# A change to a kernel

A Trainium2 kernel in raw Bass. Each change is traced through the code before it is run; then its result is given, and at the end why.

## The inputs

From the reference program:

~~~python
D_MODEL = 2048
BATCH = 1
SEQ = 256
DEPTH = 2
HEAD_DIM = 128
N_HEADS = D_MODEL // HEAD_DIM
N_SB_HEADS = N_HEADS // 2
N_FOX_HEADS = N_HEADS - N_SB_HEADS
Q_BLOCK = 128
POOL_WINDOWS = (2, 4, 8, 16)
N_POOL_GROUPS = len(POOL_WINDOWS)
POOL_GROUP = D_MODEL // N_POOL_GROUPS
D_FF = ((int(8 * D_MODEL / 3) + 255) // 256) * 256
CONV_WIDTH = 3
N_MOD = 6
EPS = 1e-6
N_ATTN_LAYERS = (DEPTH + 1) // 2
N_POOL_LAYERS = DEPTH // 2
kernel_name = "stickbreak_fox_pool_convffn_adaln"
_drawn_inputs = setup_inputs
def setup_inputs(seed: int = 0) -> dict:
    key = jax.random.key(seed)
    ks = jax.random.split(key, 16)
    n = jax.random.normal
    D, F2 = D_MODEL, 2 * D_FF
    return {
        "x": n(ks[0], (BATCH, SEQ, D), jnp.float32),
        "c": n(ks[1], (BATCH, D), jnp.float32),
        "w_mod": n(ks[2], (DEPTH, D, N_MOD * D), jnp.float32) * (0.5 * D ** -0.5),
        "b_mod": n(ks[3], (DEPTH, N_MOD * D), jnp.float32) * 0.02,
        "norm_gain": 1.0 + 0.1 * n(ks[4], (DEPTH, 2, D), jnp.float32),
        "w_attn_in": n(ks[5], (N_ATTN_LAYERS, D, 3 * D + N_FOX_HEADS), jnp.float32) * D ** -0.5,
        "b_forget": jax.random.uniform(ks[6], (N_ATTN_LAYERS, N_FOX_HEADS), jnp.float32, 1.0, 4.0),
        "w_attn_out": n(ks[7], (N_ATTN_LAYERS, D, D), jnp.float32) * D ** -0.5,
        "w_pool": n(ks[8], (N_POOL_LAYERS, N_POOL_GROUPS, POOL_GROUP, POOL_GROUP), jnp.float32) * POOL_GROUP ** -0.5,
        "pool_scale": 1.0 + 0.1 * n(ks[9], (N_POOL_LAYERS, D), jnp.float32),
        "w_up": n(ks[10], (DEPTH, D, F2), jnp.float32) * D ** -0.5,
        "conv_w": n(ks[11], (DEPTH, CONV_WIDTH, F2), jnp.float32) * CONV_WIDTH ** -0.5,
        "conv_b": n(ks[12], (DEPTH, F2), jnp.float32) * 0.02,
        "w_down": n(ks[13], (DEPTH, D_FF, D), jnp.float32) * D_FF ** -0.5,
        "final_gain": 1.0 + 0.1 * n(ks[14], (D,), jnp.float32),
    }
def setup_inputs(seed=0):
    import zlib
    import numpy as np
    out = dict(_drawn_inputs(seed))
    spreads = {}
    factors = {'conv_b': 7.199}
    for name, (base, spread) in spreads.items():
        noise = np.random.default_rng([zlib.crc32(name.encode()), seed]).standard_normal(out[name].shape)
        drawn = base * np.exp(spread * noise) if base else spread * noise
        out[name] = __import__('jax').numpy.asarray(drawn.astype(out[name].dtype))
    for name, factor in factors.items():
        out[name] = (out[name] * factor).astype(out[name].dtype)
    return out
~~~

## The kernel

This version passes the check below. Parts that the changes do not touch are left out, as marked.

~~~python
from contextlib import ExitStack
import concourse.bass as bass
from concourse import mybir
ALU = mybir.AluOpType
ACT = mybir.ActivationFunctionType
F32 = mybir.dt.float32
F32R = mybir.dt.float32r
AX_X = mybir.AxisListType.X
P = 128
NEG = -1.0e30
EPS = 1e-6
ds = bass.ds
def decoder_trunk(nc, x, c, w_mod, b_mod, norm_gain, w_attn_in, b_forget, w_attn_out, w_pool,
                  pool_scale, w_up, conv_w, conv_b, w_down, final_gain, out):
    _, SEQ, D = x.shape
    LAYERS = w_mod.shape[0]
# ... lines 17 to 20 left out
    QT = SEQ // P
    KT = D // P
# ... lines 23 to 28 left out
    UNIT_K, UNIT_N = 4, 512
    Q_QKV, Q_OUT, Q_UP, Q_DOWN = 12, 4, 2 * FT // 4, FT // 4
    QUAD_OUT = Q_QKV
    QUAD_FFN = [Q_QKV + Q_OUT, Q_QKV + Q_OUT + Q_UP + Q_DOWN + 1]
# ... lines 33 to 38 left out
    G_OUT = Q_QKV
    G_FFN = [G_OUT + 4, G_OUT + 4 + 2 * 11 + 12 + 4]
    G_POOL = G_FFN[1] - 4
    CHUNKS = w_mod.shape[2] // 512
    SH1, SC1, G1, SH2, SC2, G2 = [16 * n for n in range(6)]
    with ExitStack() as ctx:
        def sb(name, shape, dt=F32):
            return ctx.enter_context(nc.sbuf_tensor(name, shape, dt))
# ... lines 47 to 54 stand in the diff
        early = nc.alloc_sbuf_tensor_at("early", [P, 8, 2, 512], F32, offset=g_at)
        held1 = nc.alloc_sbuf_tensor_at("held1", [P, 12 * SEQ], F32, offset=g_at + 4 * 4 * SEQ)
        held0 = nc.alloc_sbuf_tensor_at("held0", [P, 12 * SEQ], F32, offset=g_at + 4 * 20 * SEQ)
        raw = sb("raw", [P, 4, UNIT_K * UNIT_N])
        w_hi = sb("w_hi", [P, 4, 2, UNIT_N], F32R)
        w_lo = sb("w_lo", [P, 4, 2, UNIT_N], F32R)
        mraw = sb("mraw", [P, 4, 2, 512])
        macc = sb("macc", [P, 2, 2, 512])
        prm = sb("prm", [P, 11 * P])
        mods = sb("mods", [P, LAYERS * 96])
        amul = sb("amul", [P, 2 * LAYERS, KT])
# ... lines 66 to 68 left out
        nrm = sb("nrm", [P, 2 * LAYERS + 1, 4, QT])
        scrap = sb("scrap", [P, 1])
        ident = sb("ident", [P, P])
        ones = sb("ones", [P, P])
# ... lines 73 to 79 left out
        work = sb("work", [P, 6144])
# ... lines 81 to 86 left out
        ps = ctx.enter_context(nc.psum_tensor("ps", [P, 8, 512], F32))
# ... lines 88 to 91 left out
        qT = work[:, 1024:2048].rearrange("p (h t) -> p h t", h=4)
        vv = work[:, 2048:3072].rearrange("p (a n) -> p a n", a=QT)
# ... lines 94 to 97 left out
        K_OF, Q_OF, V_OF = (kT, k1, kT, k3), (qT, q1, qT, qT), (vv, v1, vv, vv)
        att = work[:, 3072:3072 + 8 * 384].rearrange("p (b n) -> p b n", b=8)
        ya = work[:, 0:1024].rearrange("p (t n) -> p t n", t=4)
        yg = work[:, 1024:2048].rearrange("p (t n) -> p t n", t=4)
# ... lines 102 to 107 stand in the diff
        grow_mlp = work[:, 4096:6144]
        o_tok = raw[:, 0:2, :]
        CWcol = lambda l, i: (3 + 3 * l + i) * P
        CBcol = lambda l: (9 + l) * P
        GAIN, PSC, FGAIN = 16, 80, 96
        def mod_slot(c_all, j):
            if isinstance(c_all, int) and c_all < 2 and j >= 4:
# ... lines 115 to 122 left out
        def mod_landing(c_all, j):
# ... lines 124 to 130 left out
            elif j % 4:
                return mod_landed[j % 4], 32 * c_all + 16 * (j // 4) - 112
            return mod_landed[j % 4], 32 * c_all + 16 * (j // 4) - 16
        def bank_tile(g2, t):
            return ps[:, 2 * g2 + t // 2, (t % 2) * 256:(t % 2) * 256 + 256]
        def pool_bank(gr, a):
            return ps[:, 4 + 2 * (gr % 2) + a, :]
# ... lines 138 to 145 stand in the diff
        s_wf = sem("wf_landed")
        raw_landed = [sem(f"raw_landed{n}") for n in range(4)]
        mod_landed = [sem(f"mod_landed{n}") for n in range(4)]
        early_landed = [sem(f"early_landed{n}") for n in range(8)]
# ... lines 150 to 158 left out
        lo_ready = sem("lo_ready")
        sub_used = sem("sub_used")
        bank0_free = sem("bank0_free")
        bank1_free = sem("bank1_free")
# ... lines 163 to 166 left out
        mod_ready = sem("mod_ready")
# ... lines 168 to 181 left out
        hlo_ready = sem("hlo_ready")
# ... lines 183 to 196 left out
        att_free = sem("att_free")
        o_done = sem("o_done")
        o_hi = sem("o_hi")
# ... lines 200 to 205 stand in the diff
        glo_ready = sem("glo_ready")
        pool_y = sem("pool_y")
        pool_res = sem("pool_res")
        y_ready = sem("y_ready")
# ... lines 210 to 249 left out
        def split_at(q, j):
            u = 4 * q + j
            if isinstance(u, int) and u < START:
                n = 3 * (u // 6) + u % 6 - 3
                return 2 * n, 2 * n
            return 8 * q + 2 * j - H0, 2 * j
# ... lines 256 to 300 left out
        for g0, n in BLOCKS:
# ... lines 302 to 325 left out
        def _(sp):
            def rows(v):
                return v.rearrange("(r p) -> r p", p=P)
            sp.dma_start(prow[0:KT, 0:P], rows(c[0])).then_inc(s_c, 16)
# ... lines 330 to 402 left out
            for b in range(8):
                k0, a = 4 * (b // 2), b % 2
# ... lines 405 to 507 left out
        def _(pe):
            mm = nc.tensor.matmul
            def sub(q, j, h, k, last_half, first, act_hi, act_lo, g2):
                low, s0 = split_at(q, j)
                pe.wait_ge(lo_ready, low + h + 1)
                s = (s0 + h) % 4
                for kk in range(2):
                    for t in range(4):
                        o = bank_tile(g2, t)
                        wh, wl = (w[:, s, kk, t * P:(t + 1) * P] for w in (w_hi, w_lo))
# ... lines 518 to 522 left out
                i.then_inc(sub_used, 1)
            def unit(q, j, k0, first, last, act_hi, act_lo, g2, h_need=None, sum_of=None):
                for h in range(2):
                    if h_need is not None:
                        pe.wait_ge(hlo_ready, h_need + k0 + 2 * h + 2)
                    if h and sum_of is not None:
                        mod_sum(sum_of, 0, 0)
                    sub(q, j, h, k0 + 2 * h, last and h == 1, first and h == 0, act_hi, act_lo, g2)
            def unit_tok(q, j, k0, first, last, act_hi, act_lo, g2, h_need=None):
                for h in range(2):
                    if h_need is not None:
                        pe.wait_ge(hlo_ready, h_need + k0 + 2 * h + 2)
                    low, s0 = split_at(q, j)
                    pe.wait_ge(lo_ready, low + h + 1)
                    s = (s0 + h) % 4
                    for kk in range(2):
                        k = k0 + 2 * h + kk
                        for a in range(QT):
                            o = ps[:, 2 * g2 + a, :]
                            ah, al = (w[:, k, a * P:(a + 1) * P] for w in (act_hi, act_lo))
                            st = first and h == 0 and kk == 0
                            sp_ = last and h == 1 and kk == 1
                            mm(o, ah, w_hi[:, s, kk, :], start=st, stop=False)
# ... lines 546 to 551 stand in the diff
                pe.wait_ge(raw_landed[j], 16 * (pos // 4 + 1))
                for kk in range(UNIT_K):
                    k = 4 * ks + kk
                    pe.wait_ge(t_ready, k + 1)
                    st, sp_ = part_first(pos) and kk == 0, part_last(pos) and kk == 3
                    w = raw[:, j, UNIT_N * kk:UNIT_N * kk + UNIT_N]
                    if kind == "v":
                        for a in range(QT):
                            i = mm(ps[:, 2 * slot + a, :], xnT[:, k, a * P:(a + 1) * P], w, start=st, stop=sp_)
# ... lines 561 to 564 left out
                    if kk % 2:
                        i.then_inc(sub_used, 1)
            def group_slot_free(g):
                pe.wait_ge(bank0_free, g - 1)
                pe.wait_ge(bank1_free, g - 1)
            def mod_sum(c_all, a, o_written):
                pe.wait_ge(mod_added, c_all + 1)
                if not (isinstance(c_all, int) and c_all == 0):
                    pe.wait_ge(mod_ready, c_all)
                if o_written:
                    pe.wait_ge(o_lo, o_written)
                for t in range(4):
# ... lines 577 to 586 stand in the diff
                    if bank in GATE_BANKS[nth][:cg]:
                        pe.wait_ge(gate_ready, 4 * nth + 1)
                    for t in range(4):
                        i = mm(ps[:, bank, t * P:(t + 1) * P], col(4 * cg + t).to_broadcast([P, P]), ident[:, :],
                               start=True, stop=True)
                    i.then_inc(gate_fill, 1)
            def transposes(n, c):
                pe.wait_ge(xn_dve, 4 * n + c - 3)
# ... lines 595 to 601 stand in the diff
                elif n == 1 and c == 2:
                    pe.wait_ge(mod_ready, CH_MLP)
                elif n == 3 and c == 1:
                    pe.wait_ge(pool_res, 8)
                for p in range(2):
                    for t in range(2):
                        for a in range(QT):
                            i = nc.tensor.transpose(ps[:, T_BANKS[n][c][p], (2 * t + a) * P:(2 * t + a + 1) * P],
# ... lines 610 to 614 left out
            nc.tensor.transpose(ps[:, 7, 0:KT], prow[0:KT, 0:P], ident[0:KT, 0:KT]).then_inc(c_t, 1)
# ... lines 616 to 635 left out
            def scores(n):
                pe.wait_ge(bank1_free, max(3 * (n // 4) + 2, 6))
# ... lines 638 to 654 left out
            def suffix_sums(n):
# ... lines 656 to 660 left out
                mm(z[:, 256:384], negtri[:, :], spn[:, 256:384], start=False, stop=True,
                   skip_group_check=True).then_inc(cum_done, 1)
# ... lines 663 to 670 left out
            def head_out(n, mods_written):
# ... lines 672 to 680 left out
                pe.wait_ge(mod_ready, mods_written)
                pe.wait_ge(bank1_free, max(3 * (n // 4) + 3, 6))
# ... lines 683 to 685 left out
                mm(out_bank(n)[:, P:256], vb, w[:, 256:384], start=False, stop=True).then_inc(o_done, 1)
# ... lines 687 to 695 left out
            def forget_sums():
# ... lines 697 to 699 left out
                mm(ps[:, 6, NF:2 * NF], tri[:, :], nls[:, 1, :], start=False, stop=True).then_inc(f_done, 1)
            def attention_steps(pos):
# ... lines 702 to 712 left out
                if mod_sum_at(pos) is not None:
                    ch = mod_sum_at(pos)
# ... lines 715 to 724 left out
            def start_unit(pos):
                if pos in (3, 4, 5, 9, 10, 11, 15, 16, 17):
                    pe.wait_ge(part_out, 2 * (3 * (pos // 6) + pos % 6 - 3) + 2)
                elif pos > 20:
                    pe.wait_ge(bank0_free, pos - 20)
                    pe.wait_ge(bank1_free, pos - 20)
# ... lines 731 to 735 left out
                else:
                    unit(pos // 4, pos % 4, 4 * ks, part_first(pos), part_last(pos), h_hi, h_lo, "kq".index(kind),
                         h_need=0, sum_of=2 * ks + 3 if pos % 6 == 4 and ks < 3 else None)
# ... lines 739 to 750 left out
            for n, (cg, ks) in enumerate(OUT_UNITS):
                pos = 48 + n
                if n == 6:
                    pe.wait_ge(mod_ready, 12)
# ... lines 755 to 758 left out
                if ks == 0:
                    group_slot_free(G_OUT + cg)
                pe.wait_ge(o_lo, 4 * (ks + 1))
                unit_tok(QUAD_OUT + n // 4, n % 4, 4 * ks, ks == 0, ks == 3, g_hi, g_lo, cg % 2)
            group_slot_free(G_OUT + 5)
            transposes(1, 0)
            transposes(1, 1)
            def mlp(l):
                q, g, nm = QUAD_FFN[l], G_FFN[l], 2 * l + 1
                ch = 44
                gi = 11 * l
# ... lines 770 to 776 stand in the diff
                    last_block = n == 3
                    def up_pair(i):
                        first = isinstance(i, int) and i == g0 == 0
                        for half in range(2):
# ... lines 781 to 795 stand in the diff
                    else:
                        with pe.Fori(0, n) as i:
# ... lines 798 to 803 stand in the diff
                                group_slot_free(g + 2 * i + half)
# ... lines 805 to 811 stand in the diff
                        for cg in range(4):
                            group_slot_free(g + cg)
                            for ks in range(3):
# ... lines 815 to 821 stand in the diff
            pe.wait_ge(mod_ready, 44)
            gate_rows(1, lambda k: gps[:, k:k + 1])
            group_slot_free(G_POOL + 1)
            transposes(2, 0)
            transposes(2, 1)
            def pool_project(gr):
                group_slot_free(G_POOL + gr)
                unit_tok(QUAD_POOL, gr, 4 * gr, True, True, h_hi, h_lo, gr % 2, h_need=2 * KT)
            def pool_tokens(gr):
                pe.wait_ge(bank0_free, G_POOL + gr + 1)
                pe.wait_ge(bank1_free, G_POOL + gr + 1)
                pe.wait_ge(t_ready, 2 * KT + 12 + 4 * (gr % 2))
# ... lines 834 to 838 left out
                mm(pool_bank(gr, 1), pmat[:, gr, 2 * P:3 * P], z1, start=False, stop=True).then_inc(pool_y, 1)
# ... lines 840 to 849 left out
            pool_tokens(3)
            group_slot_free(G_POOL + 5)
            transposes(3, 0)
# ... lines 853 to 858 stand in the diff
            def A(o, i, f, **kw):
                return nc.scalar.activation(o, i, f, **kw)
            def split(q, j):
                act.wait_ge(raw_landed[j % 4], 16 * (q + j // 4 + 1))
                for h in range(2):
                    if slots_used(q, j, h) is not None:
                        act.wait_ge(sub_used, slots_used(q, j, h))
                    A(w_hi[:, (split_at(q, j)[1] + h) % 4, :, :],
                      raw[:, j % 4, h * 1024:(h + 1) * 1024].rearrange("p (k n) -> p k n", k=2),
                      ACT.Copy).then_inc(hi_ready, 1)
            def first_products(c_all, a, red):
# ... lines 870 to 872 left out
                for kk in range(2):
                    A(macc[:, a, kk, :], mraw[:, 0, kk, :], ACT.Copy,
                      scale=cond[:, kk:kk + 1]).then_inc(mod_first, 1)
# ... lines 876 to 885 left out
            def root(n):
                act.wait_ge(ms_ready, n + 1)
                A(nrm[:, n, 2, :], nrm[:, n, 1, :], ACT.Sqrt).then_inc(rt_ready, 1)
            def sqrt_table():
                A(scrap[:, :], ones[:, 0:1], ACT.Sqrt)
            def gate_copy(nth, cg):
                row = grow_out if nth == 0 else grow_mlp
                act.wait_ge(gate_fill, 4 * nth + cg + 1)
                A(row[:, 512 * cg:512 * cg + 512], ps[:, GATE_BANKS[nth][cg], :], ACT.Copy).then_inc(gate_ready, 1)
            def normalized(n, c):
                if c >= 2:
                    act.wait_ge(x_t, 8 * n + 2 * c - 2)
                A(xn[:, c % 2, 1, :], x_tok[:, 1, 512 * c:512 * c + 512], ACT.Copy,
                  scale=nrm[:, n, 3, 1:2]).then_inc(xn_act, 1)
            def modulate(n, tiles=range(KT)):
                for t in tiles:
                    act.wait_ge(t_ready, n * KT + t + 1)
                    A(h_hi[:, t, :], tmpn[:, t % 4, :] if n else xnT[:, t, :], ACT.Copy).then_inc(hhi_ready, 1)
            act.wait_ge(c_t, 1)
            A(cond[:, :], ps[:, 7, 0:KT], ACT.Silu).then_inc(cond_s, 1)
# ... lines 906 to 918 left out
            for a in range(QT):
                act.wait_ge(sq_ready, 8)
                A(xn_first[:, a, :], x_tok[:, a, :], ACT.Copy, scale=nrm[:, 0, 3, a:a + 1]).then_inc(xn0_ready, 1)
            for b in range(8):
                act.wait_ge(x_t, b + 1)
                A(xnT[:, 2 * b:2 * b + 2, :].rearrange("p a n -> p (a n)"), ps[:, b % 4, :],
                  ACT.Copy).then_inc(x_copied, 1)
            def part_copy(pos):
                hg, kind, ks = qkv_unit(pos)
                dst, at = (held0, held1)[hg], 1024 * "kqv".index(kind)
                act.wait_ge(sub_used, 2 * pos + 2)
# ... lines 930 to 948 left out
            def softplus_tail(n):
# ... lines 950 to 953 left out
                A(L, z, ACT.Abs).then_inc(sb_act, 1)
                act.wait_ge(sb_act, 2 * n + 1)
                A(L, L, ACT.Exp, scale=-1.0).then_inc(sb_act, 1)
                act.wait_ge(sb_act, 2 * n + 2)
                A(L, L, ACT.Ln, bias=1.0).then_inc(l_ready, 1)
# ... lines 959 to 971 left out
            def stick_weights(n):
                act.wait_ge(att_free, ALLOC[("z", n)] + 1)
                A(weights_buf(n), weights_buf(n), ACT.Exp).then_inc(w_ready, 1)
            def head_hi(n):
                act.wait_ge(o_done, n + 1)
                A(g_hi[:, n, :], out_bank(n), ACT.Copy).then_inc(o_hi, 1)
            def attention_steps(pos):
                if pos == 22:
                    act.wait_ge(f_dve, 1)
                    A(fg[:, 1], fg[:, 0], ACT.Abs).then_inc(f_act, 1)
                    act.wait_ge(f_act, 1)
                    A(fg[:, 2], fg[:, 1], ACT.Exp, scale=-1.0).then_inc(f_act, 1)
                    act.wait_ge(f_act, 2)
                    A(fg[:, 3], fg[:, 2], ACT.Ln, bias=1.0).then_inc(f_act, 1)
# ... lines 986 to 996 left out
            for pos in range(POS0, 64):
# ... lines 998 to 1010 left out
                if g is not None:
                    hg, kind, _ks = qkv_unit(pos)
                    dst = {"k": K_OF, "q": Q_OF, "v": V_OF}[kind][hg].rearrange("p a b -> p (a b)")
                    act.wait_ge(sub_used, 2 * pos + 2)
# ... lines 1015 to 1024 left out
            def boundary(n, gates, second, third):
# ... lines 1026 to 1048 left out
                if third is None:
                    pool_evict(1)
                modulate(n, range(12, KT))
            def pool_evict(u):
                if u < 3:
                    split(QUAD_POOL + (u + 2) // 4, (u + 2) % 4)
                act.wait_ge(sub_used, 8 * QUAD_POOL + 2 * u + 2)
                if u >= 2:
                    act.wait_ge(pool_y, u - 1)
# ... lines 1058 to 1068 stand in the diff
                q, g, gi = QUAD_FFN[l], G_FFN[l], 11 * l
                ch = 44
                def chunk_first(quad, j):
# ... lines 1072 to 1074 left out
                for g0, n in BLOCKS:
                    def up_pair(i):
                        for half in range(2):
                            for ks in range(4):
                                j = 4 * half + ks
                                first = isinstance(i, int) and i == g0 == 0
                                if first and j == 1:
                                    split(q + 2 * i, j + 2)
                                if l == 0:
                                    chunk_first(q + 2 * i, j)
                                elif g0 == 0 and j == 1:
# ... lines 1086 to 1097 stand in the diff
                            A(g_hi[:, ds(4 * i + 2 * b, 2), :], yg[:, 2 * b:2 * b + 2, :],
                              ACT.Copy).then_inc(ghi_ready, 1)
                    if l == 0:
                        for i in range(n):
                            up_pair(i)
                    else:
                        if g0 == 0:
                            up_pair(0)
                        with act.Fori(int(g0 == 0), n) as i:
# ... lines 1107 to 1136 left out
        def _(dve):
            V = nc.vector
# ... lines 1139 to 1143 left out
            def split(q, j, halves=(0, 1)):
                for h in halves:
                    high, s0 = split_at(q, j)
                    dve.wait_ge(hi_ready, high + h + 1)
                    if slots_used(q, j, h) is not None:
                        dve.wait_ge(sub_used, slots_used(q, j, h))
                    s = (s0 + h) % 4
                    V.tensor_tensor(w_lo[:, s, :, :],
                                    raw[:, j % 4, h * 1024:(h + 1) * 1024].rearrange("p (k n) -> p k n", k=2),
                                    w_hi[:, s, :, :].bitcast(F32), ALU.subtract).then_inc(lo_ready, 1)
            def piece(c_all, j, a):
                if j:
                    dve.wait_ge(*mod_landing(c_all, j))
                    for kk in range(2):
                        k = 2 * j + kk
                        if j == 1:
                            dve.wait_ge(mod_first, 2 * c_all + kk + 1)
                        else:
                            dve.wait_ge(mod_acc, 14 * c_all + k - 3)
                        V.scalar_tensor_tensor(macc[:, a, kk, :], mod_slot(c_all, j)[:, kk, :], cond[:, k:k + 1],
                                               macc[:, a, kk, :], ALU.mult, ALU.add).then_inc(mod_acc, 1)
                if j == 7:
                    dve.wait_ge(mod_acc, 14 * c_all + 14)
                    V.tensor_tensor(macc[:, a, 0, :], macc[:, a, 0, :], macc[:, a, 1, :],
                                    ALU.add).then_inc(mod_added, 1)
            def mod_bias(c_all, l, c_l):
                dve.wait_ge(mod_red, c_all + 1)
                V.tensor_tensor(mods[:, ds(4 * c_l + 96 * l, 4)], ps[:, 7, 256:260],
                                prm[:, ds(P * (1 + l) + 4 * c_l, 4)], ALU.add).then_inc(mod_ready, 1)
            def gate_row(c_all):
# ... lines 1174 to 1180 stand in the diff
                step(V.reduce_sum(nrm[:, n, 0, :], ssq[:, n, :, :], AX_X))
                V.tensor_scalar(nrm[:, n, 1, :], nrm[:, n, 0, :], 1.0 / D, EPS, ALU.mult, ALU.add).then_inc(ms_ready, 1)
            def norm_rstd(n):
                dve.wait_ge(rt_ready, n + 1)
                V.reciprocal(nrm[:, n, 3, :], nrm[:, n, 2, :]).then_inc(rn_ready, 1)
                dve.wait_ge(rn_ready, n + 1)
            def norm_gain_vec(n, k0=0, k1=KT):
                l, m = n // 2, n % 2
                dve.wait_ge(mod_ready, k1 // 2 if n == 0 else 24 * l + (20 if m else 8))
# ... lines 1190 to 1193 left out
            def normalized(n, c):
                if c >= 2:
                    dve.wait_ge(x_t, 8 * n + 2 * c - 2)
                V.tensor_scalar(xn[:, c % 2, 0, :], x_tok[:, 0, 512 * c:512 * c + 512], nrm[:, n, 3, 0:1], None,
                                ALU.mult).then_inc(xn_dve, 1)
            def shift_at(n):
                return 96 * (n // 2) + (SH2 if n % 2 else SH1)
            def scaled(n, t):
                if n == 0:
                    dve.wait_ge(x_copied, t // 2 + 1)
                    src, dst = xnT[:, t, :], xnT[:, t, :]
                else:
                    dve.wait_ge(x_t, 8 * n + t // 2 + 1)
                    src = ps[:, T_BANKS[n][t // 4][t % 4 // 2], (t % 2) * 256:(t % 2) * 256 + 256]
                    dst = tmpn[:, t % 4, :]
                    if t >= 4:
                        dve.wait_ge(hhi_ready, n * KT + t - 3)
                        dve.wait_ge(hlo_ready, n * KT + t - 3)
                V.tensor_scalar(dst, src, amul[:, n, t:t + 1], mods[:, shift_at(n) + t:shift_at(n) + t + 1],
                                ALU.mult, ALU.add).then_inc(t_ready, 1)
            def h_rest(n, t):
                dve.wait_ge(t_ready, n * KT + t + 1)
                dve.wait_ge(hhi_ready, n * KT + t + 1)
                V.tensor_tensor(h_lo[:, t, :], tmpn[:, t % 4, :] if n else xnT[:, t, :],
                                h_hi[:, t, :].bitcast(F32), ALU.subtract).then_inc(hlo_ready, 1)
# ... lines 1219 to 1224 left out
            def residual(g, used, slot, row, col, gates, before):
                dve.wait_ge(sub_used, used)
                dve.wait_ge(gate_ready, gates)
                if before is not None:
                    dve.wait_ge(x_done, before)
                for a in range(QT):
                    V.tensor_tensor(gated[:, a, :], ps[:, 2 * slot + a, :], row[:, ds(col, 512)],
                                    ALU.mult).then_inc((bank0_free, bank1_free)[a], 1)
                for a in range(QT):
                    dve.wait_ge((bank0_free, bank1_free)[a], g + 1)
                    V.tensor_tensor(x_tok[:, a, ds(col, 512)], x_tok[:, a, ds(col, 512)], gated[:, a, :],
                                    ALU.add).then_inc(x_done, 1)
            def part_add(pos):
                hg, kind, ks = qkv_unit(pos)
                slot = "kqv".index(kind)
                kept = (held0, held1)[hg][:, 1024 * slot:1024 * slot + 1024]
                dst = work[:, 1024 * slot:1024 * slot + 1024] if pos > 20 else kept
                dve.wait_ge(sub_used, 2 * pos + 2)
                if pos > 20:
                    dve.wait_ge(hhi_ready, KT)
                for b in range(2):
                    done = part_out if pos < 18 else (bank0_free, bank1_free)[b]
                    V.scalar_tensor_tensor(dst[:, 512 * b:512 * b + 512], ps[:, 2 * slot + b, :],
                                           SCALE if kind == "q" else 1.0, kept[:, 512 * b:512 * b + 512],
                                           ALU.mult, ALU.add).then_inc(done, 1)
# ... lines 1250 to 1252 left out
            for ch in range(8):
                first = 6 * (ch // 2 - 1)
# ... lines 1255 to 1281 left out
            def stick_softplus(n):
# ... lines 1283 to 1287 left out
                V.tensor_tensor(spn, spn, keep[:, :], ALU.mult).then_inc(sp_ready, 1)
            def stick_exponent(n):
# ... lines 1290 to 1292 left out
                V.scalar_tensor_tensor(weights_buf(n), att_bank(("z", n)), 0.0, drop[:, :],
                                       ALU.min, ALU.add).then_inc(att_free, 1)
            def softmax_bias(n):
# ... lines 1296 to 1302 left out
                V.tensor_tensor(pb, att_bank(("z", n)), dropf[:, :], ALU.add).then_inc(att_free, 1)
# ... lines 1304 to 1309 left out
            def softmax_rsum(n):
                f = n - NSB
                dve.wait_ge(p_exp, 2 * f + 2)
                V.reciprocal(fst[:, 4, f, :], fst[:, 3, f, :]).then_inc(rsum_ready, 1)
            def take_flipped(n):
                dve.wait_ge(cum_done, n + 1)
                dve.wait_ge(o_done, max(n - 3, NSB))
                V.tensor_copy(weights_buf(n), att_bank(("c", n))).then_inc(att_free, 1)
# ... lines 1318 to 1321 left out
            def attention_steps(pos):
# ... lines 1323 to 1329 left out
                if pos == 23:
                    dve.wait_ge(f_act, 3)
                    V.scalar_tensor_tensor(nls[:, :, :], fg[:, 0], 0.0, fg[:, 3],
                                           ALU.max, ALU.add).then_inc(f_dve, 1)
# ... lines 1334 to 1358 left out
            for pos in range(POS0, 64):
# ... lines 1360 to 1364 left out
                for ch, j in mod_at(pos):
                    piece(ch, j, (ch + 1) % 2)
# ... lines 1367 to 1371 left out
                n = pos - 48
                if n == 15:
                    norm_gain_vec(1)
# ... lines 1375 to 1380 stand in the diff
                    for tap, sh in ((1, 1), (0, 2)):
                        for t in (2 * b, 2 * b + 1):
# ... lines 1383 to 1394 stand in the diff
                gates, before = 4 * l + 4, 32 * l + 8
                def chunk_pieces(quad, j):
                    for c, p in MLP_AT[mlp_step(quad, j)] if l == 0 else ():
                        piece(c, p, (c + 1) % 2)
                def chunk_bias(quad, j):
                    c = MLP_SUM.get(mlp_step(quad, j)) if l == 0 else None
                    if c is not None and c < 24:
                        gate_row(c)
                    elif c is not None:
                        mod_bias(c, c // CHUNKS, c % CHUNKS)
                for g0, n in BLOCKS:
                    last_block = n == 3
                    def up_pair(i):
                        for half in range(2):
                            for ks in range(4):
                                j = 4 * half + ks
                                first = isinstance(i, int) and i == g0 == 0
                                if first and j == 1:
# ... lines 1413 to 1415 left out
                                elif g0 == 0 and j in (1, 2, 5, 6):
                                    p0 = 2 * (1, 2, 5, 6).index(j)
                                    for p in (p0, p0 + 1):
                                        piece(i + ch, p, 0)
                                if not (first and j < 2):
# ... lines 1421 to 1432 stand in the diff
                            dve.wait_ge(ghi_ready, 2 * i + (2 * (gi + g0) + b + 1))
# ... lines 1434 to 1441 stand in the diff
                    else:
                        with dve.Fori(0, n) as i:
                            up_pair(i)
                    q += 2 * n
                    g += 2 * n
                    if g0 == 0:
                        dve.wait_ge(mod_ready, 24 * (l + 1))
                    if not last_block:
                        for i in range(2):
                            for j in range(8):
                                chunk_pieces(q + 2 * i, j)
# ... lines 1453 to 1459 stand in the diff
                        before += 8
                    else:
                        for u in range(12):
                            chunk_pieces(q, u)
                            if l == 0 and u == 8:
                                dve.wait_ge(mod_ready, 24 + 12)
                                V.tensor_tensor(gps[:, :], mods[:, 96 + G1:96 + G1 + KT], prm[:, PSC:PSC + KT],
                                                ALU.mult).then_inc(gps_ready, 1)
                                norm_gain_vec(2)
                            if u < 11 and 4 * q + u + 2 < UNITS:
                                split(q + (u + 2) // 4, (u + 2) % 4)
# ... lines 1471 to 1477 stand in the diff
                normalized(n, 0)
                normalized(n, 1)
                modulate(n, range(0, 4))
# ... lines 1481 to 1484 left out
                if third is not None:
# ... lines 1486 to 1492 left out
            def pool_evict(u):
                if u < 3:
                    split(QUAD_POOL + (u + 2) // 4, (u + 2) % 4)
                dve.wait_ge(sub_used, 8 * QUAD_POOL + 2 * u + 2)
# ... lines 1497 to 1500 left out
                V.tensor_copy(zs[:, u % 2, 1, :], ps[:, 2 * (u % 2) + 1, :]).then_inc(bank1_free, 1)
# ... lines 1502 to 1505 left out
            def pool_residual(gr):
# ... lines 1507 to 1509 left out
                for a in range(QT):
                    V.tensor_tensor(gated[:, a, :], pool_bank(gr, a), grow_mlp[:, 512 * gr:512 * gr + 512],
                                    ALU.mult).then_inc(pool_res, 1)
                for a in range(QT):
                    dve.wait_ge(pool_res, 2 * gr + a + 1)
                    V.tensor_tensor(x_tok[:, a, 512 * gr:512 * gr + 512], x_tok[:, a, 512 * gr:512 * gr + 512],
                                    gated[:, a, :], ALU.add).then_inc(x_done, 1)
# ... lines 1517 to 1526 left out
            norm_rstd(4)
            for b in range(8):
                cg, a = b // 2, b % 2
# ... lines 1530 to 1536 stand in the diff
    import numpy as np
    import concourse.bacc as bacc
    from concourse import mybir as mb
# ... lines 1540 to 1551 left out
~~~

## The check

Each version is built for the chip and then run in the instruction-level simulator with its race detector on. The run must end, and the outputs must be finite and agree with the reference within bounds. A version can fail by a data race, a semaphore race, a deadlock, NaN or inf, wrong values, a read of memory that it has not written, or a refusal by the build. The simulator fills memory that was never written with NaN and refuses most reads of bytes that still belong to an earlier tile. The race detector takes semaphore waits and drains, with what follows from them, as order. Queue order serves between TensorE's matmuls and transposes, except in the row-tile case below; on another engine it does not order a compute instruction's write after an earlier compute instruction's read, whatever the distance. It also counts as data races, when nothing orders them, two engines on one PSUM bank and 32-partition quadrant, reads included; two matmuls from different row tiles of one tiling mode into one bank and quadrant; and two Pool instructions in which different Q7 cores both read or both write the same 16 partitions, the cores being counted from each operand's start partition. A wait on an engine's compute instruction covers its earlier compute instructions. Most reads of SBUF or PSUM bytes last written under another tensor's name are refused, padding included.

## Change 1, to the kernel above

~~~diff
--- before.py
+++ after.py
@@ -47,8 +47,8 @@
         def sem(name):
             return ctx.enter_context(nc.semaphore(name))
         x_tok = sb("x_tok", [P, QT, D])
-        h_hi = sb("h_hi", [P, KT, SEQ], F32R)
-        h_lo = sb("h_lo", [P, KT, SEQ], F32R)
+        h_both = sb("h_both", [P, 2, KT, SEQ], F32R)
+        h_hi, h_lo = h_both[:, 0], h_both[:, 1]
         g_at = nc.sbuf_base
         g_hi = sb("g_hi", [P, 16, SEQ], F32R)
         g_lo = sb("g_lo", [P, 16, SEQ], F32R)
@@ -102,6 +102,7 @@
         zs = work[:, 0:2048].rearrange("p (b a n) -> p b a n", b=2, a=QT)
         xn = work[:, 0:2048].rearrange("p (s a n) -> p s a n", s=2, a=QT)
         tmpn = work[:, 2048:3072].rearrange("p (t n) -> p t n", t=4)
+        wide = work[:, 2048:3072].rearrange("p (t n) -> p t n", t=4)
         junk = work[:, 2048:3072].rearrange("p (a n) -> p a n", a=QT)
         gated = work[:, 3072:4096].rearrange("p (a n) -> p a n", a=QT)
         grow_out = work[:, 0:2048]
@@ -138,8 +139,8 @@
         ROWS = [112, 96, 96] + [FT2] * 8
         XD = [0, 0, 24, 32, 56]
         T_BANKS = {1: ((2, 3), (4, 5), (6, 7), (2, 3)), 2: ((4, 5), (6, 7), (4, 5), (6, 7)),
-                   3: ((2, 3), (4, 5), (6, 7), (2, 3))}
-        GATE_BANKS = {0: (4, 5, 6, 4), 1: (4, 5, 6, 7), 2: (4, 5, 6, 7)}
+                   3: ((4, 5), (6, 7), (4, 5), (6, 7))}
+        GATE_BANKS = {0: (4, 5, 6, 4), 1: (4, 5, 6, 7), 2: (0, 1, 2, 3)}
         s_c = sem("c_landed")
         s_prm = sem("prm_landed")
         s_x = sem("x_landed")
@@ -200,6 +201,9 @@
         o_lo = sem("o_lo")
         conv_act = sem("conv_act")
         conv_tap = sem("conv_tap")
+        wide_copied = sem("wide_copied")
+        taps0_done = sem("taps0_done")
+        taps1_done = sem("taps1_done")
         silu_done = sem("silu_done")
         gg_ready = sem("gg_ready")
         ghi_ready = sem("ghi_ready")
@@ -546,6 +550,24 @@
                             mm(o, ah, w_lo[:, s, kk, :], start=False, stop=False)
                             i = mm(o, al, w_hi[:, s, kk, :], start=False, stop=sp_)
                     i.then_inc(sub_used, 1)
+            def unit_wide(q, j, k0, first, last, slot, h_need, gate_chunk=None):
+                for h in range(2):
+                    pe.wait_ge(hlo_ready, h_need + k0 + 2 * h + 2)
+                    if h and gate_chunk is not None:
+                        gate_sum(gate_chunk, 0, 3)
+                    low, s0 = split_at(q, j)
+                    pe.wait_ge(lo_ready, low + h + 1)
+                    s = (s0 + h) % 4
+                    for kk in range(2):
+                        k = k0 + 2 * h + kk
+                        for t in range(4):
+                            wh, wl = (w[:, s, kk, t * P:(t + 1) * P] for w in (w_hi, w_lo))
+                            o = ps[:, 4 * slot + t, :]
+                            mm(o.rearrange("p (c n) -> p c n", c=2), wh, h_both[:, :, k, :],
+                               start=first and h == 0 and kk == 0, stop=False, skip_group_check=True)
+                            i = mm(o[:, 0:SEQ], wl, h_hi[:, k, :], start=False, stop=last and h == 1 and kk == 1,
+                                   skip_group_check=True)
+                    i.then_inc(sub_used, 1)
             def unit_raw(pos):
                 hg, kind, ks = qkv_unit(pos)
                 slot, j = "kqv".index(kind), pos % 4
@@ -577,10 +599,10 @@
                     i = mm(ps[:, 7, 256 + t:257 + t], macc[:, a, 0, t * P:(t + 1) * P], ones[:, 0:1],
                            start=True, stop=True)
                 i.then_inc(mod_red, 1)
-            def gate_sum(c_all, a):
+            def gate_sum(c_all, a, bank):
                 pe.wait_ge(mod_added, c_all + 1)
                 pe.wait_ge(mod_ready, c_all)
-                mm(ps[:, (4, 5, 6, 4)[c_all % 4], :], ones[:, :], macc[:, a, 0, :],
+                mm(ps[:, bank, :], ones[:, :], macc[:, a, 0, :],
                    start=True, stop=True).then_inc(mod_red, 1)
             def gate_rows(nth, col):
                 for cg, bank in enumerate(GATE_BANKS[nth]):
@@ -595,7 +617,7 @@
                 pe.wait_ge(xn_act, 4 * n + c - 3)
                 if n == 2 and c < 2:
                     pe.wait_ge(gate_ready, 2 * n + 2 * c + 2)
-                elif n == 2:
+                elif n == 2 or n == 3 and c >= 2:
                     pe.wait_ge(t_ready, n * KT + 4 * c - 4)
                 elif c == 3:
                     pe.wait_ge(t_ready, n * KT + 4)
@@ -770,7 +792,7 @@
                 def chunk_sum(quad, j):
                     c = MLP_SUM.get(mlp_step(quad, j)) if l == 0 else None
                     if c is not None and c < 24:
-                        gate_sum(c, (c + 1) % 2)
+                        gate_sum(c, (c + 1) % 2, (4, 5, 6, 4)[c % 4])
                     elif c is not None:
                         mod_sum(c, (c + 1) % 2, NH)
                 for g0, n in BLOCKS:
@@ -781,15 +803,18 @@
                             group_slot_free(g + 2 * i + half)
                             if first and half:
                                 pe.wait_ge(t_ready, KT * nm + KT)
+                            if l == 1 and g0 == 0 and not first and half == 0:
+                                pe.wait_ge(mod_ready, i + ch)
                             for ks in range(4):
                                 if l == 0:
                                     chunk_sum(q + 2 * i + half, ks)
-                                unit(q + 2 * i + half, ks, 4 * ks, ks == 0, ks == 3, h_hi, h_lo, half,
-                                     h_need=KT * nm)
+                                    unit(q + 2 * i + half, ks, 4 * ks, ks == 0, ks == 3, h_hi, h_lo, half,
+                                         h_need=KT * nm)
+                                else:
+                                    unit_wide(q + 2 * i + half, ks, 4 * ks, ks == 0, ks == 3, half, KT * nm,
+                                              i + ch if g0 == 0 and half == 1 and ks == 3 else None)
                                 if first and half == 0 and ks < 2:
                                     transposes(nm, ks + 2)
-                        if l == 1 and g0 == 0:
-                            gate_sum(i + ch, 0)
                     if l == 0 or g0 == 0:
                         for i in range(n):
                             up_pair(i)
@@ -798,6 +823,8 @@
                             up_pair(i)
                     q += 2 * n
                     g += 2 * n
+                    if l == 1 and g0 == 0:
+                        pe.wait_ge(mod_ready, 48)
                     if not last_block:
                         for i in range(2):
                             for half in range(2):
@@ -805,7 +832,7 @@
                                 for ks in range(4):
                                     chunk_sum(q + 2 * i + half, ks)
                                     pe.wait_ge(glo_ready, 2 * (gi + g0 + ks + 1))
-                                    unit_tok(q + 2 * i + half, ks, 4 * ks, ks == 0, ks == 3, g_hi, g_lo, half)
+                                    unit_tok(q + 2 * i + half, ks, 4 * ks, ks == 0, ks == 3, g_hi, g_lo, half + 2 * l * i)
                         q += 4
                         g += 4
                     else:
@@ -815,7 +842,7 @@
                                 u = 3 * cg + ks
                                 chunk_sum(q, u)
                                 pe.wait_ge(glo_ready, 2 * (gi + g0 + ks + 1))
-                                unit_tok(q + u // 4, u % 4, 4 * ks, ks == 0, ks == 2, g_hi, g_lo, cg % 2)
+                                unit_tok(q + u // 4, u % 4, 4 * ks, ks == 0, ks == 2, g_hi, g_lo, cg if l else cg % 2)
             mlp(0)
             pe.wait_ge(gps_ready, 1)
             pe.wait_ge(t_ready, 2 * KT)
@@ -853,6 +880,7 @@
             transposes(3, 1)
             mlp(1)
             pe.wait_ge(gate_ready, 8)
+            group_slot_free(G_FFN[1] + 33)
             gate_rows(2, lambda k: prm[:, FGAIN + k:FGAIN + k + 1])
         @block.scalar
         def _(act):
@@ -1058,11 +1086,20 @@
                 else:
                     act.wait_ge(x_t, 2 * 8 + 2 * u + 6)
                 A(zs[:, u % 2, 0, :], ps[:, 2 * (u % 2), :], ACT.Copy).then_inc(bank0_free, 1)
-            def conv_last_tap(l, used, dst, first_tile, slot, need):
+            def wide_copy(used, slot, n):
+                act.wait_ge(sub_used, used)
+                for b in range(2):
+                    if not (isinstance(n, int) and n == 0):
+                        act.wait_ge((taps0_done, taps1_done)[b], n)
+                    A(wide[:, 2 * b:2 * b + 2, :], ps[:, 4 * slot + 2 * b:4 * slot + 2 * b + 2, SEQ:2 * SEQ],
+                      ACT.Copy).then_inc(wide_copied, 1)
+            def conv_last_tap(l, used, dst, first_tile, slot, need, freed):
                 act.wait_ge(sub_used, used)
                 act.wait_ge(gg_ready, need)
                 for t in range(4):
-                    A(dst[:, t, :], bank_tile(slot, t), ACT.Identity,
+                    if l and t % 2 == 0:
+                        act.wait_ge((bank0_free, bank1_free)[t // 2], freed)
+                    A(dst[:, t, :], wide[:, t, :] if l else bank_tile(slot, t), ACT.Identity,
                       scale=prm[:, ds(first_tile + CWcol(l, 2) + t, 1)],
                       bias=prm[:, ds(first_tile + CBcol(l) + t, 1)]).then_inc(conv_act, 1)
             def mlp(l):
@@ -1086,12 +1123,17 @@
                                     first_products(i + ch, 0, i + ch)
                                 if not (first and j < 2):
                                     split(q + 2 * i, j + 2)
+                                if ks == 3 and l == 1:
+                                    wide_copy(8 * q + 16 * i + 8 * (half + 1), half, 2 * i + (2 * g0 + half))
                                 if ks == 3:
                                     conv_last_tap(l, 8 * q + 16 * i + 8 * (half + 1), (ya, yg)[half],
                                                   4 * i + (4 * g0 + FT * half), half,
-                                                  2 * i + (2 * (gi + g0) + 1))
+                                                  2 * i + (2 * (gi + g0) + 1), g + 2 * i + half + 1)
                         for b in range(2):
-                            act.wait_ge((bank0_free, bank1_free)[b], g + 2 * i + 2)
+                            if l == 0:
+                                act.wait_ge((bank0_free, bank1_free)[b], g + 2 * i + 2)
+                            else:
+                                act.wait_ge((taps0_done, taps1_done)[b], 2 * i + (2 * g0 + 2))
                             A(yg[:, 2 * b:2 * b + 2, :], yg[:, 2 * b:2 * b + 2, :], ACT.Silu).then_inc(silu_done, 1)
                         for b in range(2):
                             act.wait_ge(gg_ready, 2 * i + (2 * (gi + g0) + b + 2))
@@ -1174,7 +1216,7 @@
                 cg = c_all % 4
                 dve.wait_ge(mod_red, c_all + 1)
                 dve.wait_ge(gate_bias, 16 if c_all < 24 else 32)
-                V.tensor_tensor(grow_mlp[:, 512 * cg:512 * cg + 512], ps[:, (4, 5, 6, 4)[cg], :],
+                V.tensor_tensor(grow_mlp[:, 512 * cg:512 * cg + 512], ps[:, (4, 5, 6, 4)[cg] if c_all < 24 else 3, :],
                                 grow_mlp[:, 512 * cg:512 * cg + 512], ALU.add).then_inc(mod_ready, 1)
             def norm_stats(n):
                 dve.wait_ge(sq_ready, 8 * n + 8)
@@ -1375,6 +1417,11 @@
                 if n in (6, 7, 11, 15):
                     cg = {6: 0, 7: 1, 11: 2, 15: 3}[n]
                     residual(G_OUT + cg, 2 * (pos + 1), cg % 2, grow_out, 512 * cg, cg + 1, 2 * cg if cg else None)
+            def wide_add(slot, n):
+                for b in range(2):
+                    dve.wait_ge(wide_copied, 2 * n + b + 1)
+                    V.tensor_tensor(wide[:, 2 * b:2 * b + 2, :], ps[:, 4 * slot + 2 * b:4 * slot + 2 * b + 2, 0:SEQ],
+                                    wide[:, 2 * b:2 * b + 2, :], ALU.add).then_inc((bank0_free, bank1_free)[b], 1)
             def conv_taps(l, dst, first_tile, slot, c0):
                 for b in range(2):
                     dve.wait_ge(conv_act, c0 + 2 * b + 2)
@@ -1383,12 +1430,12 @@
                             if tap == 0:
                                 dve.wait_ge(conv_tap, c0 + t + 1)
                             i = V.scalar_tensor_tensor(
-                                dst[:, t, sh:SEQ], bank_tile(slot, t)[:, 0:SEQ - sh],
+                                dst[:, t, sh:SEQ], (wide[:, t, :] if l else bank_tile(slot, t))[:, 0:SEQ - sh],
                                 prm[:, ds(first_tile + CWcol(l, tap) + t, 1)], dst[:, t, sh:SEQ],
                                 ALU.mult, ALU.add)
                             if tap == 1:
                                 i.then_inc(conv_tap, 1)
-                    i.then_inc((bank0_free, bank1_free)[b], 1)
+                    i.then_inc(((bank0_free, bank1_free), (taps0_done, taps1_done))[l][b], 1)
             def mlp(l):
                 q, g, gi = QUAD_FFN[l], G_FFN[l], 11 * l
                 ch = 44
@@ -1421,12 +1468,19 @@
                                     split(q + 2 * i, j + 2)
                                 if l == 0:
                                     chunk_bias(q + 2 * i, j)
+                                if l == 1 and g0 == 0 and j == 7:
+                                    gate_row(i + ch)
+                                if ks == 3 and l == 1:
+                                    wide_add(half, 2 * i + (2 * g0 + half))
                                 if ks == 3:
                                     conv_taps(l, (ya, yg)[half], 4 * i + (4 * g0 + FT * half), half,
                                               8 * i + (8 * (gi + g0) + 4 * half))
                         for b in range(2):
                             dve.wait_ge(silu_done, 2 * i + (2 * (gi + g0) + b + 1))
-                            dve.wait_ge((bank0_free, bank1_free)[b], g + 2 * i + 1)
+                            if l == 0:
+                                dve.wait_ge((bank0_free, bank1_free)[b], g + 2 * i + 1)
+                            else:
+                                dve.wait_ge((taps0_done, taps1_done)[b], 2 * i + (2 * g0 + 1))
                             V.tensor_tensor(yg[:, 2 * b:2 * b + 2, :], yg[:, 2 * b:2 * b + 2, :],
                                             ya[:, 2 * b:2 * b + 2, :], ALU.mult).then_inc(gg_ready, 1)
                         for b in range(2):
@@ -1434,8 +1488,6 @@
                             V.tensor_tensor(g_lo[:, ds(4 * i + 2 * b, 2), :], yg[:, 2 * b:2 * b + 2, :],
                                             g_hi[:, ds(4 * i + 2 * b, 2), :].bitcast(F32),
                                             ALU.subtract).then_inc(glo_ready, 1)
-                        if l == 1 and g0 == 0:
-                            gate_row(i + ch)
                     if l == 0 or g0 == 0:
                         for i in range(n):
                             up_pair(i)
@@ -1453,7 +1505,7 @@
                                 split(q + 2 * i, j + 2)
                                 chunk_bias(q + 2 * i, j)
                                 if j % 4 == 3:
-                                    residual(g + 2 * i + j // 4, 8 * q + 16 * i + 2 * j + 2, j // 4, grow_mlp,
+                                    residual(g + 2 * i + j // 4, 8 * q + 16 * i + 2 * j + 2, j // 4 + 2 * l * i, grow_mlp,
                                              1024 * i + 512 * (j // 4), gates, 4 * i + (before + 2 * (j // 4)))
                         q += 4
                         g += 4
@@ -1471,7 +1523,7 @@
                             chunk_bias(q, u)
                             if u % 3 == 2:
                                 cg = u // 3
-                                residual(g + cg, 8 * q + 2 * u + 2, cg % 2, grow_mlp, 512 * cg, gates, before + 2 * cg)
+                                residual(g + cg, 8 * q + 2 * u + 2, cg if l else cg % 2, grow_mlp, 512 * cg, gates, before + 2 * cg)
             def boundary(n, second, third):
                 norm_stats(n)
                 norm_rstd(n)
@@ -1530,7 +1582,7 @@
                 if a == 0:
                     dve.wait_ge(gate_fill, 8 + cg + 1)
                 V.scalar_tensor_tensor(o_tok[:, a, 512 * cg:512 * cg + 512], x_tok[:, a, 512 * cg:512 * cg + 512],
-                                       nrm[:, 4, 3, a:a + 1], ps[:, 4 + cg, :], ALU.mult, ALU.mult).then_inc(y_ready, 1)
+                                       nrm[:, 4, 3, a:a + 1], ps[:, GATE_BANKS[2][cg], :], ALU.mult, ALU.mult).then_inc(y_ready, 1)
 _INS = ["x", "c", "w_mod", "b_mod", "norm_gain", "w_attn_in", "b_forget", "w_attn_out", "w_pool",
         "pool_scale", "w_up", "conv_w", "conv_b", "w_down", "final_gain"]
 def kernel(**inputs):
~~~

### Trace

1. The hunks, in order.
- `h_hi`, `h_lo` become the two halves of one tensor `h_both`; the size is unchanged.
- `wide` is a new view of `work[:, 2048:3072]`, the bytes of `tmpn` and `junk`.
- `T_BANKS[3]` becomes (4,5),(6,7),(4,5),(6,7); `GATE_BANKS[2]` becomes 0..3.
- New semaphores: `wide_copied`, `taps0_done`, `taps1_done`.
- `unit_wide` on PE: banks `4*slot+t`, with an optional `gate_sum` into bank 3.
- `gate_sum` takes a bank; `transposes` waits on `t_ready` for n=3, c>=2.
- PE `mlp`: layer 1 uses `unit_wide`, gains `mod_ready` waits, and its down projection uses slots 0..3.
- PE tail: `group_slot_free(G_FFN[1] + 33)`.
- ACT: `wide_copy`; `conv_last_tap` reads `wide`; Silu waits on taps.
- DVE: `gate_row` reads bank 3 and moves to j=7; `wide_add`; taps read `wide`; residual slots; the final read uses `GATE_BANKS[2]`.

2. Constants. D_FF=5632, FT=44, KT=16, `G_FFN` = [16, 54], `G_POOL` = 50, nm=3 for l=1. `BLOCKS` is left out; `gi = 11 * l`, chunks 44..47 and `n == 3` fit blocks of 4, 4, 3. Layer 1 then has groups 54..61 up, 62..65 down, 66..73 up, 74..77 down, 78..83 up, 84..87 down.

3. Accumulation in `unit_wide`. Each tile t owns a whole bank of 512 fp32. The first matmul writes `hi|lo` over all 512 columns with `start`; the `wl` matmul adds into columns 0:256. One group per bank, so no start clears another group's bits. The moving operand `h_both[:, :, k, :]` is F32R with 512 elements and a later step inside the partition row. Columns 0:256 hold wh·hi + wl·hi, columns 256:512 hold wh·lo; their sum is the three-product form. All writers use the name `h_both`.

4. First pair, i=0, half 0 (group 54, banks 0..3). Are banks 2 and 3, new to half 0, free? They last served pool group 53, evicted by `pool_evict`, and PE passed `group_slot_free(G_POOL + 5)`, which needs both counters at 54. Transposes of norm 3 now go to banks 4..7, clear of this group.

5. `transposes(3, 2)` rewrites banks 4,5, read by `scaled` for t=0..3; the new wait is `t_ready >= 48+8-4 = 52`. For c=3, banks 6,7 were read for t=4..7, and the wait is 56. Both cover the reads. The dropped `pool_res >= 8` branch belongs to c=1, which still reaches it. Half 1 (banks 4..7) starts behind `t_ready >= 64`, after all reads of transposes.

6. First write of `wide` over `tmpn`. `wide_copy` waits `sub_used >= 8q+8`; PE reaches that only after `hlo_ready >= 48+16`, and `h_rest` is the last reader of `tmpn`, itself behind `hhi_ready`. Closed by that chain.

7. ACT and DVE on one bank. ACT reads columns 256:512 of two banks and increments `wide_copied`; DVE waits `2n+b+1` (n=0: 1, 2; n=21: 43, 44) before reading the same two banks. While DVE reads the b=0 banks, ACT reads the b=1 banks: different banks. `wide_add` increments `bank{b}_free` once per group, taking group 54 to 55.

8. Reuse of `wide`. `conv_last_tap` waits `freed = g+2i+half+1` (55 for the first) before tiles 0 and 2. Taps wait `conv_act >= c0+2b+2`, which follows those waits. The next `wide_copy` waits `taps{b}_done >= n`, the count after group n-1; that increment sits on the last tap, and the taps followed ACT's own reads through `conv_act`. So the overwrite follows both readers. Silu waits taps `2i+2g0+2` (yg group), the product waits `2i+2g0+1` (ya group) plus `silu_done`.

9. Reuse of `ya`, `yg`. Earlier readers include the product of the previous pair, covered by `gg_ready >= need`; the `g_lo` subtraction reads `yg` of pair i-1. The taps of pair i half 0 follow it on DVE, and ACT waits `taps >= n` before half 1's `conv_last_tap`, so the order holds.

10. Bank reuse in the up phase. `group_slot_free(G)` waits for G-1, meaning group G-2 of the same half is read by `wide_add`, which follows ACT's copies.

11. `gate_sum(i+44, 0, 3)` lands in half 1, ks=3, h=1. Is bank 3 free? It belongs to half 0 of this pair, group 54+2i, read by `wide_copy` and `wide_add` b=1. PE's `group_slot_free` for half 1 covers only group 53+2i. `gate_sum` waits `mod_added >= c+1`, incremented by `piece(c, 7)` at j=6 on DVE, after `wide_add` at j=3 in DVE order. A wait on an engine's compute instruction covers its earlier compute instructions, and `wide_add` followed `wide_copied`. Closed.

12. Deadlock there? DVE at j=7 runs `split(j+2)`, then `gate_row` waiting `mod_red`. PE needs `mod_added` (j=6) and `mod_ready >= c` (previous pair's j=7, or 44 already awaited). `split(q, 9)` waits on `sub_used` through `slots_used`, which is left out; four slots mean unit 9 needs unit 7's halves. Half h=1 of unit 7 follows `gate_sum`, which needs nothing later than j=6, so PE proceeds. ACT's `first_products(i+ch, 0, i+ch)` at j=1 needs the previous reduction, issued before this pair.

13. Bank 3 after `gate_row`. Pair i half 0 waits `mod_ready >= i+44`: `gate_row(c)` raises it to c+1, so i=1 needs 45, from chunk 44. After the block, 48 follows chunk 47. `grow_mlp` is read by `residual` after `mod_ready >= 48` on DVE. `gate_row` reads bank 3 while ACT's half 1 copy reads banks 4..7; ACT's next read of bank 3 follows PE's wait.

14. Down projection, slots 0..3, banks 2s, 2s+1. Group 62 waits 61: group 60 (banks 0..3) is read. Group 63 (banks 2,3) waits 62. Group 64 (banks 4,5) waits 63, and group 61 finished at 62. Group 65 takes banks 6,7. `residual` uses the same slot, `j // 4 + 2*l*i`. Next up group 66 (banks 0..3) waits 65: groups 62, 63 read. Group 67 (banks 4..7) waits 66: groups 64, 65 read. Last block: 84 waits 83 (group 82 read), 86 waits 85 (group 83 read at 84).

15. Final gates. `group_slot_free(87)` waits 86: groups 84 and 85, banks 0..3, are read. `gate_rows(2)` has no repeated bank. DVE reads bank cg after `gate_fill >= 9+cg`, while PE writes only higher banks. Any other reader of the final gate banks would be in lines left out; `gate_copy` follows `GATE_BANKS`.

16. Layer 0 keeps its banks and counts, since `2*l*i` is 0 and `cg % 2` stays. The loop-register waits such as `2 * i + (2 * g0 + half)` are affine in i; `isinstance(n, int) and n == 0` occurs only in the unrolled first pair. The PSUM read `ps[:, b0:b0+2, 256:512]` steps one bank, which the Trainium skill page "SBUF — State Buffer" reports as reaching the next bank of the same partition. `wide_add` has one PSUM input.

17. No fault was found in the printed lines. The riskiest new access is the `gate_sum` write into bank 3, closed by `pe.wait_ge(mod_added, c_all + 1)` before it and `pe.wait_ge(mod_ready, i + ch)` after it. The forecast is a pass.

Verdict before the run: it passes the check (chance of passing: 80 in 100).

### Result

The version passed the check. It also gave the right result on a Trainium2 chip.

## Why change 1 passed

A near version read memory that it had not written, or went out of bounds:

~~~text
RuntimeError: Attempt to read data for sbuf tensor h_both_49 (id: 9) accessed memory that's potentially conflicting with
  - h_hi (line 46, 
~~~

From that version to this one:

~~~diff
--- before.py
+++ after.py
@@ -48,8 +48,6 @@
             return ctx.enter_context(nc.semaphore(name))
         x_tok = sb("x_tok", [P, QT, D])
-        h_at = nc.sbuf_base
-        h_hi = sb("h_hi", [P, KT, SEQ], F32R)
-        h_lo = sb("h_lo", [P, KT, SEQ], F32R)
-        h_both = nc.alloc_sbuf_tensor_at("h_both", [P, 2, KT, SEQ], F32R, offset=h_at)
+        h_both = sb("h_both", [P, 2, KT, SEQ], F32R)
+        h_hi, h_lo = h_both[:, 0], h_both[:, 1]
         g_at = nc.sbuf_base
         g_hi = sb("g_hi", [P, 16, SEQ], F32R)
~~~

The weakest place is the name under which the wide matmul reads its moving operand. `unit_wide` reads `h_both[:, :, k, :]`, the hi and lo halves in one access. Those bytes are written by ACT in `modulate` through `h_hi[:, t, :]` and by DVE in `h_rest` through `h_lo[:, t, :]`. The deciding rule comes from the check: most reads of SBUF or PSUM bytes last written under another tensor's name are refused.

`h_hi, h_lo = h_both[:, 0], h_both[:, 1]` keeps this right. Both names are views of the one tensor `h_both`, so writer and reader carry the same name. `pe.wait_ge(hlo_ready, h_need + k0 + 2 * h + 2)` orders the read after both writes.

The near version allocated `h_hi` and `h_lo` as separate tensors and laid `h_both` over them with `alloc_sbuf_tensor_at("h_both", ..., offset=h_at)`. No printed line writes under `h_both` there, so its read met bytes owned by `h_hi`. The message names that pair: "sbuf tensor h_both_49" against "h_hi". The refusal concerns names. If the two tensors were adjacent the chip would likely have read the intended bytes; that version on a chip is not run.

The riskiest ordering, `gate_sum` into bank 3, is held by `pe.wait_ge(mod_added, c_all + 1)` before the write and `pe.wait_ge(mod_ready, i + ch)` before the next pair reuses the bank.

The trace in hindsight. Step 3 decided it: "All writers use the name `h_both`" closes the fault the near version met, though step 17 ranked the bank 3 write riskier. Step 5 calls the `pool_res >= 8` branch dropped, which is false: the diff leaves that branch unchanged. Its conclusion, that c=1 still reaches the branch, holds. Step 2 inferred blocks of 4, 4, 3 from left-out `BLOCKS`; the group and chunk numbers in steps 13, 14 and 15 rest on that, and `G_FFN[1] + 33` = 87 agrees. Step 4 relied on the partly left-out `pool_evict`, step 12 on the left-out `slots_used` and the left-out wait in `first_products`, step 15 on unseen readers of the final gate banks. The pass settles those doubts for the check: no deadlock and no race was reported.

To carry over. When a change reads two SBUF tensors through one wider operand, check that the writers store through views of that same tensor. Most reads through an alias placed over them with `alloc_sbuf_tensor_at`, of bytes last written under the other names, are refused by the check.
